# A change to a kernel

A Trainium2 kernel in raw Bass. Each change is traced through the code before it is run; then its result is given, and at the end why.

## The inputs

From the reference program:

~~~python
D_MODEL = 1024
BATCH = 1
SEQ = 1024
DEPTH = 1
D_MIX = D_MODEL
M_HEADS = 4
M_DH = 96
M_W = M_HEADS * M_DH
M_CHUNK = 64
M_CONV = 4
A_HEADS = 6
A_KV = 2
A_DH = 64
A_W = A_HEADS * A_DH
A_KVW = A_KV * A_DH
WINDOW = 128
S_HEADS = 4
S_DH = 64
S_W = S_HEADS * S_DH
S_BLOCK = 128
EPS = 1e-6
SPLITS = (M_W, M_W, M_HEADS, M_HEADS, M_W,
          A_W, A_KVW, A_KVW, A_W,
          S_W, S_W, S_W, S_W)
N_IN = int(sum(SPLITS))
OFFSETS = tuple(int(o) for o in np.cumsum(SPLITS)[:-1])
DEPTH_2 = 2
N_EVEN = (DEPTH_2 + 1) // 2
N_ODD = DEPTH_2 // 2
NSA_HEADS = 8
HEAD_DIM = 64
KV_GROUPS = 2
HEADS_PER_GROUP = NSA_HEADS // KV_GROUPS
N_BRANCH = 3
CMP_BLOCK = 32
CMP_STRIDE = 16
CMP_HIDDEN = 128
SEL_BLOCK = 64
SEL_TOPK = 8
WINDOW_2 = 512
Q_BLOCK = 128
FORCE_BONUS = 1e4
NEG = -1e30
POOL_WIDTH = D_MODEL // 2
POOL_WINDOWS = (2, 4, 8, 16)
POOL_GROUPS = len(POOL_WINDOWS)
POOL_GROUP_DIM = POOL_WIDTH // POOL_GROUPS
NSA_WIDTH = NSA_HEADS * HEAD_DIM
CONV_WIDTH = 31
def setup_inputs(seed=0):
    out = dict(first_inputs(seed))
    for name, value in second_inputs(seed + 1).items():
        if name != "x":
            out[name + "_2"] = value
    return out
def setup_inputs(seed=0):
    import zlib
    import numpy as np
    out = dict(_drawn_inputs(seed))
    spreads = {}
    factors = {'g_post': 2.948,
     'm_conv_b': 6.396,
     'm_b_i': 64.0,
     'm_norm_g': 4.623,
     'm_skip': 7.615,
     'a_sinks': 43.937,
     'cmp_pos_k_2': 29.645,
     'conv_b_pw1_2': 6.078,
     'conv_b_dw_2': 3.332,
     'conv_ln_b_2': 6.388,
     'conv_b_pw2_2': 3.951,
     'cmp_pos_v_2': 3.131}
    for name, (base, spread) in spreads.items():
        noise = np.random.default_rng([zlib.crc32(name.encode()), seed]).standard_normal(out[name].shape)
        drawn = base * np.exp(spread * noise) if base else spread * noise
        out[name] = __import__('jax').numpy.asarray(drawn.astype(out[name].dtype))
    for name, factor in factors.items():
        out[name] = (out[name] * factor).astype(out[name].dtype)
    return out
~~~

## The kernel

This version passes the check below. Parts that the changes do not touch are left out, as marked.

~~~python
import concourse.bass as bass
from concourse import mybir
from contextlib import ExitStack
F32 = mybir.dt.float32
F32R = mybir.dt.float32r
ALU = mybir.AluOpType
ACT = mybir.ActivationFunctionType
AX = mybir.AxisListType
P = 128
S = 1024
D = 1024
KC = D // P
TB = S // P
EPS = 1e-6
# ... lines 15 to 38 left out
SLOT = KC * VGW
(V_C, V_BMOD, V_GPRE, V_GPOST, V_MIX, V_FFN, V_BPW1, V_BDW, V_LNG, V_LNB, V_BPW2) = (
    0, 8, 32, 40, 48, 64, 80, 96, 104, 112, 120)
V_WDW, V_FINAL = 128, 376
V_CW, V_CB, V_NG, V_SKIP, V_PS = 384, 400, 404, 408, 412
V_POS = 416
N_COLS = 448
# ... lines 46 to 49 left out
def build(nc, x, c, w_mod, b_mod, g_pre, g_post, w_in, m_conv_w, m_conv_b, m_wq, m_wk, m_b_i, m_b_f,
# ... lines 51 to 55 left out
    with ExitStack() as ctx:
# ... lines 57 to 65 left out
        def sem(name):
            return ctx.enter_context(nc.semaphore(name))
        A_RING = 4 * KC * S
        A_SC = A_RING + 4 * 2 * SLOT
        A_SMALL = A_SC + 4 * 4 * S
        A_MAIN = A_SMALL + 4352
        A_BIG = A_MAIN + 4 * KC * S
        A_DISTS = A_BIG + 4 * FC * S
        xt = place("xt", [P, KC, S], 0)
        qt = place("qt", [P, N_H, S], 0, F32R)
        ring = place("ring", [P, 2, SLOT], A_RING)
        ring_parts = place("ring_parts", [P, 2, SLOT], A_RING, F32R)
        sc = place("sc", [P, 4, S], A_SC)
        cols = place("cols", [P, N_COLS], A_SMALL)
        ident = place("ident", [P, P], A_SMALL + 1792)
        ones = place("ones", [P, P], A_SMALL + 2304)
        stat = place("stat", [P, 16, 4], A_SMALL + 2816)
        misc = place("misc", [P, 288], A_SMALL + 3072)
        ht = place("ht", [P, KC, S], A_MAIN)
# ... lines 85 to 89 left out
        h_part = [place("h_" + part_, [P, KC, S], A_MAIN + 32768 * p_, F32R) for p_, part_ in enumerate(("high", "low"))]
        w_part = [place("w_" + part_, [P, 2, KC * GC], A_MAIN + 65536 + 16384 * p_, F32R)
                  for p_, part_ in enumerate(("high", "low"))]
        act_part = [place("act_" + part_, [P, 2, 2, S], A_MAIN + 98304 + 16384 * p_, F32R)
                    for p_, part_ in enumerate(("high", "low"))]
# ... lines 95 to 98 left out
        ps = ctx.enter_context(nc.psum_tensor("ps", [P, 4096], F32))
        def bank(b, n=1):
            return ps[:, 512 * b:512 * (b + n)]
        def part(a, shape=None, parts=P):
            n = 1
            for s_ in shape:
                n *= s_
            v = big[0:parts, a:a + n]
            if len(shape) == 2:
                return v.rearrange("p (a b) -> p a b", a=shape[0])
# ... lines 109 to 114 stand in the diff
        mz = part(9216, (M_H, S), M_D)
        cu = place("cu", [M_D, M_H, S], 0)
        mkt = place("mkt", [M_D, M_H, S], 16384)
        mk = part(5120, (TB, M_H, M_D))
        qk = part(8192, (2, M_H, M_D), M_D)
        mu = part(13312, (M_H, S + 3), M_D)
# ... lines 121 to 147 left out
        vb = part(20768, (N_G, P))
        hid = part(21024, (2, N_CMP + 1))
        hbias = part(21152, (2,))
        cdist = part(21156, (TB, N_CMP))
        force = part(21664, (TB, 16))
        imp = part(21792, (16 * 6,))
# ... lines 154 to 160 stand in the diff
        root_sum, root_col = misc[:, 272:280], misc[:, 280:288]
        w2k, w2v = misc[:, 64:192], misc[:, 192:256]
        zp = part(8192, (KC, 2, HALF))
        zc = zp[:, :, :, 0:S // 2]
        flat_sc = sc[:, :, :].rearrange("p a b -> p (a b)")
        tap_tiles = flat_sc[:, 0:3 * CONV_W * 32].rearrange("p (c t n) -> p c t n", c=3, t=CONV_W)
# ... lines 167 to 170 left out
        sum_taps = part(22144, (N_EVEN, KC))
        s = Signals()
        s.w_used = sem("w_used")
        s.par_in = sem("par_in")
        s.x_in = sem("x_in")
        s.small_in = sem("small_in")
        s.const_ok = sem("const_ok")
        s.stage_end = sem("stage_end")
        s.tr_done = sem("tr_done")
        s.tr_free = sem("tr_free")
# ... lines 181 to 186 stand in the diff
        s.rs_made = sem("rs_made")
        s.rs_wide = sem("rs_wide")
        s.sum_done = sem("sum_done")
        s.h_mul = sem("h_mul")
        s.h_hi = sem("h_hi")
        s.h_ok = sem("h_ok")
# ... lines 193 to 274 left out
        s.cmp_hid = sem("cmp_hid")
        s.cmp_h2 = sem("cmp_h2")
        s.cmp_copied = sem("cmp_copied")
        s.pool_d = sem("pool_d")
        s.pool_mm = sem("pool_mm")
        s.mean_done = sem("mean_done")
# ... lines 281 to 290 stand in the diff
        T_YM = len(tiles)
        tiles += [1] * 2
        T_OUT = len(tiles)
        tiles += [1] * 2
        T_NIN = len(tiles)
        NIN_TILES = "kv_c w1 q q w1 k v u u".split()
        tiles += [{"kv_c": 1, "w1": 1, "q": 4, "k": 2, "v": 2, "u": 1}[kind] for kind in NIN_TILES]
        T_POOL = len(tiles)
        tiles += [1]
        T_MIX = len(tiles)
        tiles += [1] * KC
        T_F = []
        T_F.append(len(tiles)); tiles += [1] * G_T
        T_PW1 = len(tiles)
        tiles += [1] * 2 * KC
        T_PW2 = len(tiles)
        tiles += [1] * KC
        T_F.append(len(tiles)); tiles += [1] * G_T
        arrives = [16 * sum(tiles[t % 2:t + 1:2]) for t in range(len(tiles))]
        SPLIT = [T_MIX <= t for t in range(len(tiles))]
        def splits(t):
            return sum(SPLIT[0:t + 1])
        def freed(t):
            if SPLIT[t - 2]:
                return s.w_split, splits(t - 2)
            return s.w_used, t - 1 - splits(t - 2)
        def raw_of(t):
            return ring[:, t % 2, 0:KC * P]
        def parts_of(t):
            return [ring_parts[:, t % 2, KC * P * (1 + p_):KC * P * (2 + p_)] for p_ in range(2)]
        def slot(t, parts=P):
            return ring[0:parts, t % 2, :]
        def tile_of(t, k, n):
            return slot(t)[:, 0:k * n].rearrange("p (k n) -> p k n", k=k)
# ... lines 325 to 366 left out
        def nsa_table():
            units, banks, pieces, turns, rows = [], [0] * 4, 0, 0, 0
            for o, i in enumerate(NSA_ORDER):
                for br, kind in enumerate(("cmp", "win", "sel")):
# ... lines 371 to 408 left out
        N_PAR = 21
# ... lines 410 to 433 left out
        def _(sp):
            def load(dst, src, arrived):
                sp.dma_start(dst, src).then_inc(arrived, 16)
            for half in range(2):
                load(big[:, 4096 * half:4096 * half + 4096].rearrange("p (t d) -> p t d", d=D),
# ... lines 439 to 445 stand in the diff
            load(r0[V_GPRE:V_GPRE + 8, :], g_pre[0].rearrange("(a b) -> a b", b=P), s.par_in)
            load(r0[V_GPOST:V_GPOST + 8, :], g_post[0].rearrange("(a b) -> a b", b=P), s.par_in)
            load(r0[V_MIX:V_MIX + 16, :], mix_norm_2.rearrange("l (a b) -> (l a) b", b=P), s.par_in)
            load(r0[V_FFN:V_FFN + 16, :], ffn_norm_2.rearrange("l (a b) -> (l a) b", b=P), s.par_in)
            load(r0[V_BPW1:V_BPW1 + 16, :], conv_b_pw1_2[0].rearrange("(a b) -> a b", b=P), s.par_in)
            load(r0[V_BDW:V_BDW + 8, :], conv_b_dw_2[0].rearrange("(a b) -> a b", b=P), s.par_in)
            load(r0[V_LNG:V_LNG + 8, :], conv_ln_g_2[0].rearrange("(a b) -> a b", b=P), s.par_in)
            load(r0[V_LNB:V_LNB + 8, :], conv_ln_b_2[0].rearrange("(a b) -> a b", b=P), s.par_in)
            load(r0[V_BPW2:V_BPW2 + 8, :], conv_b_pw2_2[0].rearrange("(a b) -> a b", b=P), s.par_in)
            wdw = conv_w_dw_2[0].rearrange("t (a b) -> (t a) b", b=P)
            load(r1, wdw[0:P, :], s.par_in)
            load(r2[0:120, :], wdw[P:248, :], s.par_in)
            load(r2[120:128, :], final_norm_2.rearrange("(a b) -> a b", b=P), s.par_in)
            sp.wait_ge(s.const_ok, 1)
            load(r3[0:16, 0:96], m_conv_w[0].rearrange("t (a b) -> (t a) b", b=96), s.par_in)
            load(r3[16:20, 0:96], m_conv_b[0].rearrange("(a b) -> a b", b=96), s.par_in)
            load(r3[20:24, 0:96], m_norm_g[0].rearrange("(a b) -> a b", b=96), s.par_in)
            load(r3[24:28, 0:96], m_skip[0].rearrange("(a b) -> a b", b=96), s.par_in)
            load(r3[28:32, :], pool_scale_2[0].rearrange("(a b) -> a b", b=P), s.par_in)
            for i, pos in enumerate((cmp_pos_k_2, cmp_pos_v_2)):
                load(r4[16 * i:16 * i + 16, :], pos[0].rearrange("(i two) d -> i (two d)", two=2), s.par_in)
            load(misc[0:4, 0:1], m_b_i[0].rearrange("(h o) -> h o", o=1), s.small_in)
            load(misc[0:4, 1:2], m_b_f[0].rearrange("(h o) -> h o", o=1), s.small_in)
            load(misc[:, 2:8], a_sinks[0:1, :].to_broadcast([P, A_H]), s.small_in)
            load(w2k[:, 0:64], cmp_k_w2_2[0], s.small_in)
            load(w2k[:, 64:128], cmp_k_w2_2[0], s.small_in)
            load(w2v, cmp_v_w2_2[0], s.small_in)
# ... lines 473 to 478 stand in the diff
                w, at, pairs = tile_of(t, KC, sum(n for _, n in pieces)), 0, []
                for c0, n in pieces:
# ... lines 481 to 488 stand in the diff
            sp.wait_ge(s.mod_done, 1)
            load(qk[:, 0], m_wq[0].rearrange("h d e -> d h e"), s.qk_in)
            load(qk[:, 1], m_wk[0].rearrange("h d e -> d h e"), s.qk_in)
            joined(T_AZ, win_v, ((C_AZ, A_W),))
            joined(T_SZ, win_v, ((C_SZ, S_W),))
# ... lines 494 to 499 left out
            for i in range(2):
                t = T_YM + i
                tile(t, (slot(t, M_D)[:, 0:2048].rearrange("p (k n) -> p k n", k=4),
                         w_out[0][0:M_W, 512 * i:512 * i + 512].rearrange("(k p) n -> p k n", p=M_D)))
            for i in range(2):
                t = T_OUT + i
                tile(t, (tile_of(t, 5, 512), w_out[0][M_W:D, 512 * i:512 * i + 512].rearrange("(k p) n -> p k n", p=P)))
            done = {"w1": 0, "q": 0, "u": 0}
            for at, kind in enumerate(NIN_TILES):
# ... lines 509 to 512 left out
                elif kind == "k":
                    joined(t, nin_v, ((768, 128), (1024, 128)))
                elif kind == "v":
                    joined(t, nin_v, ((896, 128), (1152, 152)))
                elif kind == "u":
                    joined(t, nin_v, ((1304 + 256 * i, 256),))
                elif kind == "q":
# ... lines 520 to 527 left out
            tile(t, (slot(t)[:, 0:512].rearrange("p (g e) -> p g e", g=4), pool_w_2[0].rearrange("g c e -> c g e")))
# ... lines 529 to 532 left out
            def ffn_tiles(l):
# ... lines 534 to 537 left out
                for m in range(2):
                    sp.wait_ge(s.g_out, (J_MIX, J_PW2)[l] + 7 + m)
                tile(t0, (tile_of(t0, KC, GC), gv[:, :, 0:GC]))
                tile(t0 + 1, (tile_of(t0 + 1, KC, GC), uv[:, :, 0:GC]))
                with nc.sync.Fori(0, (G_N - 1) // 2) as i:
                    for r in range(2):
                        for j in range(3):
                            t = t0 + 2 + 3 * r + j
                            sp.wait_ge(s.w_split, i * 6 + (W_S[l] + t - 1 - t0))
                            dst = tile_of(t, KC, GC) if j < 2 else tile_of(t, 2, D)
                            src = ((gv, uv)[j][:, :, bass.ds(i * (2 * GC) + GC * (r + 1), GC)] if j < 2
                                   else dv[:, bass.ds(i * 4 + 2 * r, 2), :])
                            load(dst, src, w_ready[t % 2])
                t = t0 + LAST
                tile(t, (tile_of(t, 2, D), dv[:, FC - 2:FC, :]))
# ... lines 553 to 555 left out
            for i in range(KC):
                for j in range(2):
                    t = T_PW1 + 2 * i + j
                    c0 = (D if j == 0 else 0) + P * i
                    tile(t, (tile_of(t, KC, P), p1_v[:, :, c0:c0 + P]))
            for i in range(KC):
                t = T_PW2 + i
                if i < 2:
                    sp.wait_ge((s.gate_out, s.up_out)[i], N_PW + KC)
                tile(t, (tile_of(t, KC, P), p2_v[:, :, P * i:P * i + P]))
            ffn_tiles(1)
            with nc.sync.Fori(0, TB // 2) as i:
                for j in range(2):
                    sp.wait_ge(s.out_ready, i * 2 + (j + 1))
                    sp.dma_start(out[0].rearrange("(t p) d -> p t d", p=P)[:, bass.ds(i * 2 + j, 1), :],
                                 sc[:, j:j + 1, :]).then_inc(out_done[j], 16)
            for j in range(2):
                sp.wait_ge(out_done[j], 16 * TB // 2)
        @block.tensor
        def _(pe):
            mm = pe.matmul
            def need(t):
                pe.wait_ge(w_ready[t % 2], arrives[t])
# ... lines 579 to 582 left out
            def feature_chunk(j, w, kk, src, m, norm=None, between=None):
                o = group(j)
                for half in range(2):
                    if half and between is not None:
                        between()
                    for k in range(kk):
                        if norm is not None and half == 0:
                            pe.wait_ge(s.h_ok, H_OK[norm] + k + 1)
                        last = mm(o[0:m, 512 * half:512 * half + 512], w(k), src(k)[:, 512 * half:512 * half + 512],
                                  start=k == 0, stop=k == kk - 1)
                last.then_inc(s.g_out, 1)
# ... lines 594 to 608 stand in the diff
                last.then_inc(s.tr_done, 1)
            def spread(n):
                pe.wait_ge(s.rs_made, n + 1)
                for t in range(TB):
                    last = mm(ps[:, 3072 + P * t:3072 + P * t + P], root_col[:, t:t + 1].to_broadcast([P, P]), ident[:, :],
                              start=True, stop=True)
                last.then_inc(s.rs_wide, 1)
            def norm_sum(n):
                pe.wait_ge(s.sq_used, 8 * n + 8)
                for t in range(TB):
                    last = mm(ps[:, 3072 + t:3073 + t], sc[:, 2, P * t:P * t + P], ones[:, 0:1], start=True, stop=True)
                last.then_inc(s.sum_done, 1)
# ... lines 621 to 631 stand in the diff
            def wide(t, n, c0, m, count, norm=None):
                w = tile_of(t, KC, n)
                for i in range(count):
                    feature_chunk(j[0], lambda k: w[:, k, c0 + m * i:c0 + m * i + m], KC, hs, m,
                                  norm if i == 0 else None)
                    j[0] += 1
            def tokens(t, n, c0, m, per, stride):
                w = tile_of(t, KC, n)
                for i in range(TB // per):
                    o = group(j[0])
                    for b in range(per):
                        for k in range(KC):
                            last = mm(o[:, stride * b:stride * b + m], ht[:, k, P * (per * i + b):P * (per * i + b) + P],
# ... lines 645 to 647 left out
            def gates_turned():
                pe.wait_ge(g_free[0], (J_IN + 4) // 2 + 1)
                for g in range(2):
                    for t in range(TB):
                        last = pe.transpose(ps[0:4, 2048 + 1024 * g + P * t:2048 + 1024 * g + P * t + P],
                                            gi[:, t, 4 * g:4 * g + 4], ident[:, :])
                last.then_inc(s.gates_up, 1)
            def rows_turned():
                pe.wait_ge(s.rows_d, 1)
                for t in range(TB):
                    pe.transpose(ps[:, 2048 + P * t:2048 + P * t + P], sc[:, 0, P * t:P * t + P], ident[:, :])
                for h in range(M_H):
                    last = mm(ps[:, 3072 + TB * h:3072 + TB * h + TB], selr[:, h, :], mrow[:, 2, :], start=True, stop=True)
                last.then_inc(s.rowcols, 1)
            def filled(n):
# ... lines 663 to 671 left out
                last = mm(bank(6 + f % 2)[0:m, :], tile_of(t, KC, width)[:, k, m * c_:m * c_ + m],
                          ht[:, k, 512 * (f % 2):512 * (f % 2) + 512], start=k == 0, stop=k == KC - 1)
# ... lines 674 to 695 left out
            for n in range(2 * M_H):
# ... lines 697 to 702 left out
                for half in range(2):
                    last = mm(ps[0:M_D, 1024 * (n % 2) + 512 * half:1024 * (n % 2) + 512 * half + 512],
# ... lines 705 to 707 left out
            for t in range(TB):
                if t >= 2:
                    pe.wait_ge(s.ktok_copied, t - 1)
                for h in range(M_H):
                    last = mm(ps[:, 2048 + 512 * (t % 2) + M_D * h:2048 + 512 * (t % 2) + M_D * h + M_D],
# ... lines 713 to 716 left out
            for t in range(TB):
                for h in range(M_H):
                    mm(ps[:, P * h:P * h + P], mkt[:, h, P * t:P * t + P], mq[:, h, P * t:P * t + P],
                       start=True, stop=True)
                for h in range(M_H):
                    last = mm(ps[:, 512 + P * h:512 + P * h + P], selr[:, h, :], sc[0:4, 1, P * t:P * t + P],
# ... lines 723 to 728 left out
                for h in range(M_H):
                    mm(ps[:, 2048 + 97 * h:2048 + 97 * h + 97], mq[:, h, P * t:P * t + P], ct[:, h, :],
                       start=True, stop=True)
                for h in range(M_H):
                    mm(ps[0:M_D, 1024 + 97 * h:1024 + 97 * h + 97], mk[:, t, h, :], mv[:, t, h, :],
# ... lines 734 to 736 left out
                for h in range(M_H):
                    last = mm(ps[:, 2560 + 97 * h:2560 + 97 * h + 97], sc[:, 3 * (t % 2), P * h:P * h + P],
# ... lines 739 to 979 left out
            def split_mm(o, part_, w, rows, start, stop):
                return mm(o, w, rows, start=start and part_ == 0, stop=stop and part_ == 2)
            def gates_and_ups(l, i, group_, norm=None):
                q = 3 * group_ - 1 if group_ else 0
                n = N_F[l] + 2 * group_
                for kind in range(2):
# ... lines 986 to 995 left out
                    for k, m, half in order:
                        if norm is not None and kind == 0 and m + half == 0:
                            pe.wait_ge(s.h_ok, H_OK[norm] + k + 1)
                        for p_, (wp_, rp_) in enumerate(PASSES):
# ... lines 1000 to 1003 left out
            def downs(l, i, group_, after):
# ... lines 1005 to 1009 left out
                for c_ in range(KC):
# ... lines 1011 to 1014 left out
                    for half in range(2):
                        for k in range(2):
                            for p_, (wp_, rp_) in enumerate(PASSES):
# ... lines 1018 to 1034 left out
            def tap_sums(c_, parity):
                n = PE_CONV[c_]
                for t in range(CONV_W):
                    plane, m = (t + parity) % 2, (t + parity) // 2
                    for i in range(4):
                        rows = slice(32 * i, 32 * i + 32)
                        j_ = t % 4
                        last = mm(bank(4 * parity + i)[32 * j_:32 * j_ + 32, :], tap_tiles[rows, c_, t, :],
                                  zp[rows, n, plane, m:m + 512], start=t < 4, stop=t >= CONV_W - 4)
                last.then_inc(s.conv_out, 1)
            def fold(c_, parity):
                pe.wait_ge(s.conv_taken, 2 * c_ + 2 - parity)
                for i in range(4):
                    last = mm(bank(4 * parity)[32 * i:32 * i + 32, :], stacked, quarter_sums[4 * parity + i],
# ... lines 1049 to 1051 left out
            for c_, n in enumerate(PE_CONV):
# ... lines 1053 to 1062 left out
            for k in range(KC):
# ... lines 1064 to 1067 left out
                for half in range(2):
                    last = mm(bank(2 + half), ones[:, :], zc[:, k, half, :], start=k == 0, stop=k == KC - 1)
# ... lines 1070 to 1080 left out
            for t in range(TB):
                if t >= 2:
                    pe.wait_ge(s.out_ready, t - 1)
                for k in range(KC):
                    last = pe.transpose(ps[:, 1024 * (t % 2) + P * k:1024 * (t % 2) + P * k + P],
                                        ht[:, k, P * t:P * t + P], ident[:, :])
                last.then_inc(s.ft_done, 1)
        @block.scalar
        def _(a):
            f = a.activation
            chained = [0]
            def chain(ins):
# ... lines 1093 to 1100 stand in the diff
                f(sc[:, k % 2, :], src[:, k, :], ACT.Square).then_inc(s.sq_ready, 1)
            def root(n, eps=EPS):
# ... lines 1103 to 1112 stand in the diff
                a.wait_ge(s.h_mul, k + 1)
                f(ht[:, k, :], ht[:, k, :], ACT.Identity, bias=misc[:, 16 + k:17 + k]).then_inc(s.h_ok, 1)
            def copy_out(j, jobs):
                for outs, m, per, stride, pieces, funcs, scale in jobs:
                    a.wait_ge(s.g_out, j + 1)
                    src = bank(2 * (j % 2), 2)[0:m, :]
                    for i, (o, func) in enumerate(zip(outs, funcs)):
# ... lines 1120 to 1129 left out
            a.dma_start(x_kept, xt[:, :, :]).then_inc(s.x_spilled, 16)
            w8 = A_D ** -0.5
            cp = lambda o, fn=ACT.Copy, sc_=1.0, m=P: ([o], m, 0, 0, None, [fn], sc_)
            def silu(h):
                a.wait_ge(s.conv_done, h + 1)
                f(cu[:, h, :], cu[:, h, :], ACT.Silu, bias=cols[0:M_D, V_CB + h:V_CB + h + 1]).then_inc(s.cu_ok, 1)
            copied = [0]
            def fill_copies(upto):
                while copied[0] < upto // 8:
# ... lines 1139 to 1141 left out
                    f(o, bank(6 + n % 2)[0:m, :], ACT.Copy).then_inc(s.fill_free, 1)
# ... lines 1143 to 1145 left out
            copy_out(J_IN + 1, [([mv[:, 2 * i:2 * i + 2, :, 0:M_D], gi[:, 2 * i:2 * i + 2, :]], P, 2, 512,
                                 [(0, M_W), (M_W, VGW)], [ACT.Copy] * 2, 1.0) for i in range(4)])
# ... lines 1148 to 1163 left out
            for n in range(2 * M_H):
                a.wait_ge(s.qk_done, n + 1)
                dst = mq[:, n, :] if n < M_H else mkt[:, n - M_H, :]
                f(dst, ps[0:M_D, 1024 * (n % 2):1024 * (n % 2) + 1024], ACT.Copy,
# ... lines 1168 to 1170 left out
            for t in range(TB):
# ... lines 1172 to 1180 left out
                f(intra, ps[:, 2560:2560 + 388], ACT.Copy).then_inc(s.mintra, 1)
# ... lines 1182 to 1184 left out
            for h in range(M_H):
                ins = f(mz[:, h, :], mz[:, h, :], ACT.Silu)
            ins.then_inc(s.mz_ok, 1)
            for h in range(M_H):
                f(cu[:, h, :], cu[:, h, :], ACT.Copy, scale=cols[0:M_D, V_SKIP + h:V_SKIP + h + 1])
# ... lines 1190 to 1193 left out
            for z, count in ((az, 3), (sz, 2)):
                for i in range(count):
                    f(z[:, i, :], z[:, i, :], ACT.Silu)
# ... lines 1197 to 1200 left out
            jobs += [([av[:, 2 * i:2 * i + 2, :], sv[:, 2 * i:2 * i + 2, :]], P, 2, 512, [(0, A_KVW), (A_KVW, A_W)],
                      [ACT.Copy] * 2, 1.0) for i in range(4)]
            assert copy_out(J_ATT, jobs) == J_OUT
            stage(a, "attention_in")
            def copy_pt(n, un):
# ... lines 1206 to 1210 left out
                f(sc[0:e, 2 + n % 2, 0:P * blocks], ps[0:e, 2048:2048 + P * blocks], ACT.Copy).then_inc(s.pt_copied, 1)
            def soft_attention(units, n0):
                N = len(units)
                for i in range(N + LAG):
                    if i < N:
# ... lines 1216 to 1219 left out
                        f(r[:, 3:4], misc[:, 2 + un.h:3 + un.h], ACT.Exp, bias=r[:, 0:1])
# ... lines 1221 to 1223 left out
                    for f_ in range(YM_AT(i) // M_H, YM_AT(i + 1) // M_H):
                        a.wait_ge(s.ym_out, f_ + 1)
                        f(ht[:, f_ // 2, 512 * (f_ % 2):512 * (f_ % 2) + 512], bank(2 + f_ % 2), ACT.Copy)\
# ... lines 1227 to 1244 left out
            f(ht[:, KC - 1, 512:1024], bank(3), ACT.Copy).then_inc(s.ym_copied, 1)
# ... lines 1246 to 1248 left out
            a.dma_start(xt[:, :, :], x_kept).then_inc(s.x_back, 16)
# ... lines 1250 to 1258 left out
            a.dma_start(x_kept, xt[:, :, :]).then_inc(s.x_spilled, 16)
            root(2)
            stage(a, "x_1")
            def queries(j, i):
# ... lines 1263 to 1266 left out
                f(qt[0:64, i, :], src[0:64, :], ACT.Copy, scale=N_D ** -0.5 / n_slope(i)).then_inc(s.q_high, 1)
                f(qt[64:128, 4 + i, :], src[64:128, :], ACT.Copy, scale=N_D ** -0.5 / n_slope(i + 4)).then_inc(s.q_high, 1)
# ... lines 1269 to 1314 left out
            def n_copies(un):
                for m, (_, blocks) in enumerate(un.pieces):
# ... lines 1317 to 1320 left out
                    f(pt[:, 512 * (p_ % 4):512 * (p_ % 4) + P * blocks],
                      ps[:, 2048 + 512 * (t % 2):2048 + 512 * (t % 2) + P * blocks], ACT.Copy).then_inc(s.n_copied, 1)
            for step in range(N_NSA + 6):
                if step < N_NSA:
                    n_exps(nsa_units[step])
                if step == N_NSA:
                    a.dma_start(xt[:, :, :], x_kept).then_inc(s.x_back, 16)
                if 0 <= step - 2 < N_NSA:
                    n_copies(nsa_units[step - 2])
                if step - 6 in nsa_last:
# ... lines 1331 to 1333 left out
                    f(no[:, :, P * NSA_ORDER[i]:P * NSA_ORDER[i] + P],
                      bank(4 + t % 2).rearrange("p (c t) -> p c t", c=4), ACT.Copy).then_inc(s.n_copied, 1)
            stage(a, "mixer_attended")
            def high(t):
                a.wait_ge(w_ready[t % 2], arrives[t])
                f(parts_of(t)[0], raw_of(t), ACT.Copy).then_inc(s.w_hi, 1)
            def norm_high(norm, k):
                a.wait_ge(s.h_mul, H_MUL[norm] + k + 1)
                f(h_part[0][:, k, :], sc[:, k % 2, :], ACT.Copy).then_inc(s.h_hi, 1)
            for k in range(4):
                f(h_part[0][:, k, :], no[:, k, :], ACT.Copy).then_inc(s.m_hi, 1)
            for g in range(4):
                a.wait_ge(s.pool_mm, g + 1)
                f(h_part[0][:, 4 + g, :], ps[:, 2048 + 1024 * (g % 2):3072 + 1024 * (g % 2)], ACT.Copy,
                  scale=cols[:, V_PS + g:V_PS + g + 1]).then_inc(s.m_hi, 1)
            a.wait_ge(s.m_ok, 8)
            stage(a, "mixer_turned")
            def product_squares(n, t0, j0):
                for k in range(KC):
# ... lines 1353 to 1357 left out
                    square(n, k, xt)
                root(n)
# ... lines 1360 to 1363 left out
            def gates(l, i, group_):
                for m in range(2):
# ... lines 1366 to 1369 left out
                    f(sc[:, m, :], bank(2 * m, 2), ACT.Silu).then_inc(s.gate_free, 1)
            def ffn(l, norm):
# ... lines 1372 to 1377 left out
                for k in range(KC):
                    a.wait_ge(s.down_free, N_DOWN[l] + 8 * (G_N - 1) + k + 1)
                    square(norm + 1, k, xt)
                root(norm + 1)
            a.nop().then_inc(s.gate_free, 1)
# ... lines 1383 to 1389 left out
            for n in range(KC):
# ... lines 1391 to 1394 left out
                f(sg, bank(0, 2), ACT.Sigmoid, bias=cols[:, V_BPW1 + 8 + n:V_BPW1 + 9 + n]).then_inc(s.gate_free, 1)
# ... lines 1396 to 1398 left out
            for c_, n in enumerate(PE_CONV):
                for turn, parity in enumerate((1, 0)):
# ... lines 1401 to 1403 left out
                    for i in range(4):
                        last = f(quarter_sums[4 * parity + i], bank(4 * parity + i), ACT.Copy)
                    last.then_inc(s.conv_taken, 1)
                for turn, parity in enumerate((1, 0)):
                    a.wait_ge(s.fold_out, 2 * c_ + turn + 1)
                    f(zc[:, n, parity, :], bank(4 * parity), ACT.Identity,
                      bias=cols[:, V_BDW + n:V_BDW + n + 1]).then_inc(s.zc_ok_pe, 1)
            stage(a, "convolved")
            planes = lambda row: row.rearrange("p (two m) -> p two m", two=2)
            for k in range(KC):
                a.wait_ge(s.xc_done, k + 1)
                if k >= 2:
                    a.wait_ge(s.sq_used, 8 * 5 + k - 1)
                f(planes(sc[:, k % 2, :]), zc[:, k], ACT.Square).then_inc(s.sq_ready, 1)
            high(T_PW2)
            high(T_PW2 + 1)
            root(5, LN_EPS)
            for k in range(KC):
                a.wait_ge(s.h_mul, H_MUL[5] + k + 1)
                shift, gain = cols[:, V_LNB + k:V_LNB + k + 1], cols[:, V_LNG + k:V_LNG + k + 1]
                f(planes(h_part[0][:, k, :]), zc[:, k], ACT.Silu, bias=shift, scale=gain)
                if k >= 2:
                    a.wait_ge(s.h_ok, H_OK[5] + k - 1)
                f(planes(sc[:, k % 2, :]), zc[:, k], ACT.Silu, bias=shift, scale=gain).then_inc(s.h_hi, 1)
# ... lines 1428 to 1432 left out
            for t in range(TB):
# ... lines 1434 to 1436 left out
                f(sc[:, t % 2, :], bank(2 * (t % 2), 2), ACT.Copy).then_inc(s.out_ready, 1)
        @block.vector
        def _(v):
            tt, ts, stt = v.tensor_tensor, v.tensor_scalar, v.scalar_tensor_tensor
            mul, add, sub, mx = ALU.mult, ALU.add, ALU.subtract, ALU.max
            chained = [0]
            def chain(ins):
                chained[0] += 1
                ins.then_inc(s.dve_chain, 1)
                v.wait_ge(s.dve_chain, chained[0])
# ... lines 1447 to 1450 left out
            v.nop().then_inc(s.up_free, 1)
            for _ in range(KC):
                v.nop().then_inc(s.down_free, 1)
            def sum_square(n, k):
                if k == 0:
                    return
                v.wait_ge(s.sq_ready, 8 * n + k + 1)
                if k == 1:
                    tt(sc[:, 2, :], sc[:, 0, :], sc[:, 1, :], add).then_inc(s.sq_used, 2)
                else:
                    v.wait_ge(s.sq_used, 8 * n + k)
                    tt(sc[:, 2, :], sc[:, 2, :], sc[:, k % 2, :], add).then_inc(s.sq_used, 1)
            def added_and_squared(n, put):
                for k in range(KC + 1):
                    if k < KC:
# ... lines 1466 to 1501 stand in the diff
            def convolved(h):
                jm = J_IN + (h + 4 if h else 0)
                v.wait_ge(g_free[jm % 2], jm // 2 + 1)
                w = lambda t: cols[0:M_D, V_CW + 4 * t + h:V_CW + 4 * t + h + 1]
                chain(ts(cu[:, h, :], mu[:, h, 0:S], w(0), None, mul))
                for t in range(1, M_CONV):
                    ins = stt(cu[:, h, :], mu[:, h, t:t + S], w(t), cu[:, h, :], mul, add)
# ... lines 1509 to 1520 left out
            ts(hr(0), ps[0:4, 2048:3072], misc[0:4, 0:1], None, add)
            ts(hr(1), ps[0:4, 3072:4096], misc[0:4, 1:2], None, add).then_inc(s.rows_a, 1)
            v.wait_ge(s.rows_b, 1)
            chain(stt(hr(3), hr(1), 0.0, hr(2), ALU.min, sub))
# ... lines 1525 to 1545 left out
            for t in range(TB):
# ... lines 1547 to 1555 left out
                for h in range(M_H):
                    stt(ct[:, h, :], ct[:, h, :], car[0:M_D, h, t:t + 1], ps[0:M_D, 1024 + 97 * h:1121 + 97 * h], mul, add)
                v.wait_ge(s.mintra, t + 1)
                for h in range(M_H):
                    last = stt(mv[:, t, h, :], ps[:, 2048 + 97 * h:2145 + 97 * h], rc[:, t, 32 + h:33 + h],
# ... lines 1561 to 1567 left out
            chain(stt(f0, hn[:, :, M_D], -1.0, hn[:, :, M_D], mul, mx))
            chain(tt(m0, m0, rc[:, :, 64:68], mx))
            chain(v.reciprocal(f1, f0))
# ... lines 1571 to 1573 left out
            v.tensor_reduce(f2, sqs, AX.X, add).then_inc(s.ms_sum, 1)
            v.wait_ge(s.ms_root, 1)
            chain(v.reciprocal(f1, f3))
            tt(hn[:, :, 0:M_D], hn[:, :, 0:M_D], over(f1), mul).then_inc(s.ht_ready, 1)
            v.wait_ge(s.mz_ok, 1)
            for n in range(2 * M_H):
# ... lines 1580 to 1583 left out
                stt(tmp, ps[0:M_D, 2048 + 512 * (n % 2):2560 + 512 * (n % 2)], cols[0:M_D, V_NG + h:V_NG + h + 1],
# ... lines 1585 to 1594 left out
            def divided(n, un):
# ... lines 1596 to 1599 left out
                chain(v.reciprocal(r[:, 2:3], r[:, 1:2]))
                ts(row, row, r[:, 2:3], None, mul).then_inc(s.e_done, 1)
            def selection(i, g):
# ... lines 1603 to 1605 left out
                chain(v.tensor_reduce(i0, pp[:, 4:68].rearrange("p (j n) -> p j n", n=4)[:, :, 0:3], AX.X, add))
                chain(tt(i1, pp[:, 7:68:4], pp[:, 3:64:4], add))
                chain(stt(i0, i1, 0.5, i0, mul, add))
# ... lines 1609 to 1611 left out
                chain(ts(rep, rep, -2e38, NEG, ALU.is_gt, mul))
# ... lines 1613 to 1654 left out
            def second_parts(k):
                j = J_OUT + k
                v.wait_ge(s.g_out, j + 1)
                tt(ht[:, k, :], bank(2 * (j % 2), 2), ht[:, k, :], add).then_inc(g_free[j % 2], 1)
# ... lines 1659 to 1662 left out
            def first_added(k):
                chain(stt(ht[:, k, :], ht[:, k, :], misc[:, 48 + k:49 + k], bank(6, 2), mul, mul))
                tt(xt[:, k, :], xt[:, k, :], ht[:, k, :], add).then_inc(s.x_add, 1)
# ... lines 1666 to 1746 left out
            def n_outs(un):
# ... lines 1748 to 1756 left out
                else:
# ... lines 1758 to 1764 left out
                    if un.kind == "sel" and un.g == 1:
                        v.wait_ge(s.o_taken, 6 * un.o + 6)
                        v.nop().then_inc(s.o_made, 1)
# ... lines 1768 to 1781 left out
            for g in range(4):
                v.wait_ge(s.m_hi, 5 + g)
                stt(h_part[1][:, 4 + g, :], ps[:, 2048 + 1024 * (g % 2):3072 + 1024 * (g % 2)],
                    cols[:, V_PS + g:V_PS + g + 1], h_part[0][:, 4 + g, :].bitcast(F32), mul, sub).then_inc(s.m_ok, 1)
# ... lines 1786 to 1804 left out
            def split_tile(l, i, q):
                t = T_F[l] + q
                v.wait_ge(w_ready[t % 2], i * 48 + arrives[t])
# ... lines 1808 to 1823 left out
            def add_down(l, i, group_, k):
                v.wait_ge(s.down_out, i * 16 + (N_DOWN[l] - 8 + 8 * group_ + k + 1))
                v.wait_ge(s.down_free, i * 16 + (N_DOWN[l] + 8 * (group_ - 1) + k + 1))
                tt(xt[:, k, :], bank(2 * (k % 4), 2), xt[:, k, :], add).then_inc(s.down_free, 1)
# ... lines 1828 to 1848 left out
            def ffn(l, norm, gain):
# ... lines 1850 to 1864 left out
                added_and_squared(norm + 1, lambda k: add_down(l, 0, G_N - 1, k))
                root(norm + 1)
# ... lines 1867 to 1872 left out
            pair = cols[:, V_WDW:V_WDW + 16 * N_ODD].rearrange("p (m two n) -> p m two n", two=2, n=KC)
            tt(sum_taps[:, 0:N_ODD, :], pair[:, :, 0, :], pair[:, :, 1, :], add)
            v.tensor_copy(sum_taps[:, N_ODD, :], cols[:, V_WDW + 16 * N_ODD:V_WDW + 16 * N_ODD + KC])
            chain(v.tensor_reduce(stacked, ident[:, :].rearrange("p (i b) -> p b i", i=4), AX.X, add))
            for c_, n in enumerate(PE_CONV):
                ins = tt(tap_tiles[:, c_], stacked.unsqueeze(1).to_broadcast([P, CONV_W, 32]),
                         cols[:, V_WDW + n:V_WDW + 8 * CONV_W:8].unsqueeze(2).to_broadcast([P, CONV_W, 32]), mul)
# ... lines 1880 to 1882 left out
            tap = lambda t, n: cols[:, V_WDW + 8 * t + n:V_WDW + 8 * t + n + 1]
            def gated(n):
# ... lines 1885 to 1887 left out
                stt(halves, bank(2, 2).rearrange("p (m two) -> p m two", two=2), cols[:, V_BPW1 + n:V_BPW1 + n + 1],
# ... lines 1889 to 1894 left out
            def convolve(n, steps):
# ... lines 1896 to 1898 left out
                for t in steps:
                    if t == 0:
                        chain(differences(n, later))
                        chain(ts(acc, odd[:, 0:512], sum_taps[:, 0, n:n + 1], cols[:, V_BDW + n:V_BDW + n + 1], mul, add))
                    elif t < N_EVEN:
                        chain(stt(acc, odd[:, t:t + 512], sum_taps[:, t, n:n + 1], acc, mul, add))
                    elif t == N_EVEN:
                        chain(stt(other_, later[:, 0:512], tap(1, n), acc, mul, add))
                        paired(stt(acc, even[:, 1:513], tap(2, n), acc, mul, add))
                    else:
                        m = t - N_EVEN
                        e = (m + 1) % N_EVEN
                        if m < N_ODD:
                            paired(stt(other_ if m < N_ODD - 1 else out[:, 1, :], later[:, m:m + 512], tap(2 * m + 1, n),
                                       other_, mul, add))
                        ins = stt(acc if m < N_EVEN - 1 else out[:, 0, :], even[:, e:e + 512], tap(2 * e, n), acc, mul, add)
# ... lines 1915 to 1935 left out
            added_and_squared(5, lambda k: stt(zc[:, k], planes(bank(2, 2)), -1.0 / D, zc[:, k], mul, add)
# ... lines 1937 to 1939 left out
            root(5)
# ... lines 1941 to 1948 left out
            def put_biased(k, src):
                back = xt[:, k, :].rearrange("p (m two) -> p two m", two=2)
                return stt(back, src.rearrange("p (two m) -> p two m", two=2), cols[:, V_BPW2 + k:V_BPW2 + k + 1], back,
# ... lines 1952 to 1956 left out
            scaled(xt, V_FINAL, ht)
        @block.gpsimd
        def _(g):
            chained = [0]
            def chain(ins):
                chained[0] += 1
                ins.then_inc(s.pool_chain, 1)
                g.wait_ge(s.pool_chain, chained[0])
# ... lines 1965 to 1971 stand in the diff
            dist = ht[:, 0, 0:256]
            chain(g.iota(dist, [[-1, 256]], base=P, channel_multiplier=1, allow_small_or_imprecise_dtypes=True))
            for h in range(A_H):
                o = swa_bias[:, 256 * h:256 * h + 256]
                chain(g.tensor_scalar(o, dist, -a_slope(h), 0.0, ALU.mult, ALU.add))
# ... lines 1977 to 1988 left out
            for i, un in enumerate(stick_units):
# ... lines 1990 to 2016 left out
            ta = ht[:, 0:2, :].rearrange("p a b -> p (a b)")
            tb = flat_ht[:, 1056:2096]
            chain(g.memset(ta[:, 0:16], 0.0))
            chain(g.memset(tb[:, 0:16], 0.0))
            for gi_ in range(4):
# ... lines 2022 to 2028 left out
                tw = misc[:, 256:256 + w]
# ... lines 2030 to 2033 left out
            g.nop().then_inc(s.pool_d, 1)
# ... lines 2035 to 2042 left out
_INS = ["x", "c", "w_mod", "b_mod", "g_pre", "g_post", "w_in", "m_conv_w", "m_conv_b", "m_wq", "m_wk", "m_b_i", "m_b_f",
# ... lines 2044 to 2047 left out
_OUTS = [((1, S, D), "float32")]
def kernel(**inputs):
# ... lines 2050 to 2059 left out
    for i, (shape, dtype) in enumerate(_OUTS):
# ... lines 2061 to 2065 left out
~~~

## The check

Each version is built for the chip and then run in the instruction-level simulator with its race detector on. The run must end, and the outputs must be finite and agree with the reference within bounds. A version can fail by a data race, a semaphore race, a deadlock, NaN or inf, wrong values, a read of memory that it has not written, or a refusal by the build. The simulator fills memory that was never written with NaN and refuses most reads of bytes that still belong to an earlier tile.

## Change 1, to the kernel above

~~~diff
--- before.py
+++ after.py
@@ -109,6 +109,9 @@
             if len(shape) == 3:
                 return v.rearrange("p (a b c) -> p a b c", a=shape[0], b=shape[1])
             return v
+        flat_ht = ht[:, :, :].rearrange("p a b -> p (a b)")
+        mod_at = [ring[:, 0, 0:3 * D], ring[:, 1, 0:3 * D], flat_ht[:, 4096:4096 + 3 * D], flat_ht[:, 1024:1024 + 3 * D],
+                  ring[:, 0, 0:3 * D], ring[:, 1, 0:3 * D], flat_ht[:, 4096:4096 + 3 * D], part(3136, (3 * D,))]
         mod_sum = part(KC * D, (3 * D,))
         az = part(0, (3, S))
         sz = part(3072, (2, S))
@@ -154,7 +157,6 @@
         psum_p = part(21888, (2, 68))
         pw_rc = part(22024, (16,))
         den = part(22040, (4, 4))
-        flat_ht = ht[:, :, :].rearrange("p a b -> p (a b)")
         crow = flat_ht[:, 2112:2624].rearrange("p (g n) -> p g n", g=2)
         oacc = flat_ht[:, 2624:3648].rearrange("p (i n) -> p i n", i=2)
         pt = sc[:, 2:4, :].rearrange("p a b -> p (a b)")
@@ -181,6 +183,9 @@
         s.cols_ok = sem("cols_ok")
         s.c_act = sem("c_act")
         s.mod_done = sem("mod_done")
+        s.par_up = sem("par_up")
+        s.mod_used = sem("mod_used")
+        s.mod_read = sem("mod_read")
         s.sq_ready = sem("sq_ready")
         s.sq_used = sem("sq_used")
         s.rs_ready = sem("rs_ready")
@@ -281,10 +286,11 @@
         s.xc_done = sem("xc_done")
         s.ft_done = sem("ft_done")
         s.out_ready = sem("out_ready")
+        mod_in = [sem("mod_in%d" % i) for i in range(4)]
         w_ready = [sem("w_ready0"), sem("w_ready1")]
         g_free = [sem("g_free0"), sem("g_free1")]
         out_done = [sem("out_done0"), sem("out_done1")]
-        tiles = [1] * 8
+        tiles = []
         T_IN = len(tiles)
         T_MVG, T_MU, T_MZ, T_AZ, T_SZ, T_AQ, T_AK, T_SQ, T_AV = range(T_IN, T_IN + 9)
         tiles += [1, 1, 1, 1, 1, 6, 2, 1, 2]
@@ -439,7 +445,7 @@
                      x[0].rearrange("(t p) d -> p t d", p=P)[:, 4 * half:4 * half + 4, :], s.x_in)
             def rows(v, n, w=P):
                 return v.rearrange("(a b) -> a b", b=w)
-            pr = sc[:, 0:1, :].rearrange("p a b -> p (a b)")
+            pr = sc[:, 3:4, :].rearrange("p a b -> p (a b)")
             r0, r1, r2, r3, r4 = (pr[:, P * i:P * i + P] for i in range(5))
             load(r0[V_C:V_C + 8, :], c[0].rearrange("(a b) -> a b", b=P), s.par_in)
             load(r0[V_BMOD:V_BMOD + 24, :], b_mod[0].rearrange("(a b) -> a b", b=P), s.par_in)
@@ -473,6 +479,8 @@
             def tile(t, *pairs):
                 if t >= 2:
                     sp.wait_ge(*freed(t))
+                else:
+                    sp.wait_ge(*((s.mod_used, 5), (s.mod_read, 1))[t])
                 for dst, src in pairs:
                     load(dst, src, w_ready[t % 2])
             def joined(t, src, pieces):
@@ -481,8 +489,12 @@
                     pairs.append((w[:, :, at:at + n], src[:, :, c0:c0 + n]))
                     at += n
                 tile(t, *pairs)
-            for k in range(8):
-                tile(k, (slot(k)[:, 0:3 * D], w_mod[0][k * P:(k + 1) * P, :]))
+            for k in range(KC):
+                if k == 7:
+                    sp.wait_ge(s.tr_done, KC)
+                elif k >= 4:
+                    sp.wait_ge(s.mod_used, k - 3)
+                load(mod_at[k], w_mod[0][k * P:(k + 1) * P, :], mod_in[k % 4])
             joined(T_MVG, win_v, ((C_MVG, VGW),))
             joined(T_MU, win_v, ((C_MU, M_W),))
             joined(T_MZ, win_v, ((C_MZ, M_W),))
@@ -594,15 +606,16 @@
             def used():
                 pe.drain().then_inc(s.w_used, 1)
             pe.wait_ge(s.const_ok, 2)
-            pe.wait_ge(s.par_in, 16 * N_PAR)
-            for i, (n, o) in enumerate(((128, 0), (128, 128), (128, 256), (32, V_CW), (32, V_POS))):
-                last = pe.transpose(ps[:, o:o + n], sc[0:n, 0, P * i:P * i + P], ident[0:n, 0:n])
-            last.then_inc(s.tr_done, 1)
             pe.wait_ge(s.x_in, 32)
             for k in range(KC):
                 b = 2 + 2 * (k % 2)
                 if k >= 2:
                     pe.wait_ge(s.tr_free, k - 1)
+                if k == 3:
+                    pe.wait_ge(s.par_in, 16 * N_PAR)
+                    for i, (n, o) in enumerate(((128, 0), (128, 128), (128, 256), (32, V_CW), (32, V_POS))):
+                        last = pe.transpose(ps[:, o:o + n], sc[0:n, 3, P * i:P * i + P], ident[0:n, 0:n])
+                    last.then_inc(s.par_up, 1)
                 for t in range(TB):
                     last = pe.transpose(ps[:, 512 * b + P * t:512 * b + P * t + P],
                                         big[:, D * t + P * k:D * t + P * k + P], ident[:, :])
@@ -621,11 +634,15 @@
                 if n:
                     spread(n)
             norm_sum(0)
-            pe.wait_ge(s.w_used, KC)
+            pe.wait_ge(s.mod_used, 5)
             for n in range(24):
-                last = mm(ps[:, 512 + n:513 + n], mod_sum[:, P * n:P * n + P], ones[:, 0:1], start=True, stop=True)
-            last.then_inc(s.mod_done, 1)
-            spread(0)
+                mm(ps[:, 512 + n:513 + n], mod_sum[:, P * n:P * n + P], ones[:, 0:1], start=True, stop=False)
+            for k in range(5, KC):
+                pe.wait_ge(mod_in[k % 4], 16 * (k // 4 + 1))
+                for n in range(24):
+                    last = mm(ps[:, 512 + n:513 + n], mod_at[k][:, P * n:P * n + P], misc[:, 8 + k:9 + k],
+                              start=False, stop=k == KC - 1)
+                last.then_inc((s.mod_read, s.mod_done)[k == KC - 1], 1)
             stage(pe, "loaded")
             hs = lambda k: ht[:, k, :]
             j = [J_IN]
@@ -1093,8 +1110,6 @@
                 chained[0] += 1
                 ins.then_inc(s.act_chain, 1)
                 a.wait_ge(s.act_chain, chained[0])
-            a.wait_ge(s.cols_ok, 1)
-            f(misc[:, 8:16], cols[:, V_C:V_C + 8], ACT.Silu).then_inc(s.c_act, 1)
             def square(n, k, src):
                 if 8 * n + k >= 2:
                     a.wait_ge(s.sq_used, 8 * n + k - 1)
@@ -1103,10 +1118,16 @@
                 a.wait_ge(s.sum_done, n + 1)
                 f(root_sum, ps[:, 3072:3072 + TB], ACT.Sqrt, bias=eps, scale=1.0 / D).then_inc(s.rs_ready, 1)
             for k in range(KC):
-                a.wait_ge(s.tr_free, k + 1)
-                if k == 0:
-                    a.wait_ge(s.tr_done, 1)
-                square(0, k, xt)
+                b = 2 + 2 * (k % 2)
+                a.wait_ge(s.tr_done, k + 1)
+                f(xt[:, k, :], bank(b, 2), ACT.Copy)
+                if k >= 2:
+                    a.wait_ge(s.sq_used, k - 1)
+                f(sc[:, k % 2, :], bank(b, 2), ACT.Square).then_inc(s.sq_ready, 1)
+                a.nop().then_inc(s.tr_free, 1)
+                if k == 3:
+                    a.wait_ge(s.cols_ok, 1)
+                    f(misc[:, 8:16], cols[:, V_C:V_C + 8], ACT.Silu).then_inc(s.c_act, 1)
             root(0)
             stage(a, "loaded")
             for k in range(KC):
@@ -1466,36 +1487,38 @@
                         put(k)
                     if k >= 1:
                         sum_square(n, k - 1)
-            v.wait_ge(s.tr_done, 1)
+            def root(n):
+                v.wait_ge(s.rs_ready, n + 1)
+                v.reciprocal(root_col, root_sum).then_inc(s.rs_made, 1)
+                v.wait_ge(s.rs_wide, n + 1)
+            v.wait_ge(s.par_up, 1)
             v.tensor_copy(cols[:, :], ps[:, 0:N_COLS]).then_inc(s.cols_ok, 1)
-            def turned(k):
-                v.wait_ge(s.tr_done, k + 2)
-                v.tensor_copy(xt[:, k, :], bank(2 + 2 * (k % 2), 2)).then_inc(s.tr_free, 1)
-            added_and_squared(0, turned)
+            def weighed(k):
+                v.wait_ge(mod_in[k % 4], 16 * (k // 4 + 1))
+                if k == 0:
+                    v.wait_ge(s.c_act, 1)
+                    ts(mod_sum, mod_at[k], misc[:, 8:9], None, mul).then_inc(s.mod_used, 1)
+                else:
+                    v.wait_ge(s.mod_used, k)
+                    stt(mod_sum, mod_at[k], misc[:, 8 + k:9 + k], mod_sum, mul, add).then_inc(s.mod_used, 1)
+            for k in range(KC):
+                sum_square(0, k)
+                if k in (3, 5):
+                    weighed(k // 2 - 1)
+            weighed(2)
+            root(0)
+            weighed(3)
+            weighed(4)
             v.wait_ge(s.cols_ok, 1)
             v.wait_ge(s.small_in, 96)
-            v.wait_ge(s.c_act, 1)
-            for k in range(KC):
-                v.wait_ge(w_ready[k % 2], arrives[k])
-                w = slot(k)[:, 0:3 * D]
-                if k == 0:
-                    ts(mod_sum, w, misc[:, 8:9], None, mul).then_inc(s.w_used, 1)
-                else:
-                    v.wait_ge(s.w_used, k)
-                    stt(mod_sum, w, misc[:, 8 + k:9 + k], mod_sum, mul, add).then_inc(s.w_used, 1)
             v.tensor_scalar(misc[:, 56:62], misc[:, 2:8], -1.0, None, mul)
             v.wait_ge(s.mod_done, 1)
             chain(tt(misc[:, 16:40], ps[:, 512:536], cols[:, V_BMOD:V_BMOD + 24], add))
             stt(misc[:, 40:48], misc[:, 24:32], 1.0, cols[:, V_GPRE:V_GPRE + 8], add, mul)
             tt(misc[:, 48:56], misc[:, 32:40], cols[:, V_GPOST:V_GPOST + 8], mul)
-            def root(n):
-                v.wait_ge(s.rs_ready, n + 1)
-                v.reciprocal(root_col, root_sum).then_inc(s.rs_made, 1)
-                v.wait_ge(s.rs_wide, n + 1)
             def scaled(src, g0, dst, gains=cols, made=s.h_ok):
                 for k in range(KC):
                     stt(dst[:, k, :], src[:, k, :], gains[:, g0 + k:g0 + k + 1], bank(6, 2), mul, mul).then_inc(made, 1)
-            root(0)
             stage(v, "loaded")
             scaled(xt, 40, ht, misc, s.h_mul)
             v.wait_ge(s.x_spilled, 16)
@@ -1965,7 +1988,7 @@
             def select(o, pattern, op, fill, base, mult):
                 return g.affine_select(out=o, in_=o, pattern=pattern, compare_op=op, fill=fill, base=base,
                                        channel_multiplier=mult)
-            g.memset(sc[:, 0, 384:512], 0.0).then_inc(s.const_ok, 1)
+            g.memset(sc[:, 3, 384:512], 0.0).then_inc(s.const_ok, 1)
             g.memset(ones[:, :], 1.0)
             chain(g.memset(ident[:, :], 0.0))
             select(ident[:, :], [[-1, P]], ALU.not_equal, 1.0, 0, 1).then_inc(s.const_ok, 1)
~~~

### Trace

1. The diff, hunk by hunk.
   - Names: `flat_ht` moves up. `mod_at` gives eight 3072-float homes: ring slots 0 and 1, `flat_ht[4096:7168]`, `flat_ht[1024:4096]`, the first three again, then `part(3136)` of `big`.
   - Semaphores: `par_up`, `mod_used`, `mod_read` and four `mod_in` are new. `tiles` loses its eight leading entries.
   - SP: parameter rows move from `sc` row 0 to row 3. `tile(0)` and `tile(1)` get waits. The w_mod loads go to `mod_at`.
   - PE: the parameter transposes move inside the k loop at k == 3. The modulation becomes a 24-column sum plus products for k = 5..7. `spread(0)` goes.
   - ACT: it now copies `xt` and squares from PSUM, with `a.nop()` on `tr_free`. The Silu of c moves to after k == 3.
   - DVE: `root` moves up, `weighed(k)` replaces the old loop, and `root(0)` sits between `weighed(2)` and `weighed(3)`.
   - Pool: its memset moves to `sc` row 3.

2. Do the w_mod homes collide? Loads 0..3 go to ring 0, ring 1, `flat_ht[4096:7168]` and `flat_ht[1024:4096]`. Load 4 reuses ring 0 after `mod_used` 1, load 5 ring 1 after 2, and load 6 the first `flat_ht` home after 3. These are the completions of `weighed(0)`, `weighed(1)` and `weighed(2)`. Load 7 writes `big[3136:6208]`, where x lay, after `tr_done` 8; the eight groups of PE transposes that read x have then ended. `mod_sum` starts at 8192 and is clear of it. Pool's `dist` is `ht[:, 0, 0:256]`, below 1024. The homes are ordered on the printed lines.

3. Do the semaphore counts on `mod_in` hold? `mod_in[k % 4]` reaches 16 with load k < 4 and 32 with load k + 4. Load 4 is issued only after `mod_used` 1, which follows the DVE wait for 16 on `mod_in[0]`, so no mixture can meet that wait. The same holds for 5 and 6. For `mod_in[3]`, load 7 waits for `tr_done` 8 only, not for `weighed(3)`. Loads 3 and 7 can therefore both be in flight on one semaphore while DVE waits for 16, and early engine increments of load 7 could fill the count. The Trainium skill's DMA page warns of exactly this for two DMAs in flight on one semaphore. It is a possible ambiguity.

4. Tile renumbering: T_IN is 0, and `arrives` is built from the new list. `tile(0)` waits for `mod_used` 5 (ring 0 last read by `weighed(4)`), and `tile(1)` for `mod_read` 1 (the k = 5 products, the last readers of ring 1). `tile(2)` waits for `w_used` 1, which is now the first PE `used()`. Parity is unchanged because eight entries left. This agrees.

5. Parameter rows: SP writes `sc` row 3, and Pool's memset of columns 384..511 precedes the r3 loads through `const_ok` 1. PE waits for `par_in` at k == 3 and writes bank 0. DVE waits for `par_up` and copies `cols`. ACT squares use rows 0 and 1, and DVE sums in row 2. Row 3 has no other early printed user.

6. ACT's loop: for k = 0 it waits for `tr_done` 1, copies banks 2-3 into `xt`, squares them, and then issues `a.nop().then_inc(s.tr_free, 1)`. PE at k = 2 waits for `tr_free` 1 and overwrites banks 2-3. Is the nop a completion signal for the Square? The Trainium skill's PSUM page states that a nop's increment can fire while an earlier engine instruction is still in flight, and that the increment belongs on the engine instruction. Nothing else orders PE's k = 2 transposes after the ACT reads: `sq_ready` is on the Square, but PE does not wait on it here. On the chip this is an open hazard; how the detector treats a nop is not shown.

7. Who widens the first root? `norm_sum(n)` ends with `if n:` / `spread(n)`, so `norm_sum(0)` only forms the sum and increments `sum_done`. In the old code the separate line `spread(0)` followed the modulation; it waited for `rs_made` 1 and ended with `last.then_inc(s.rs_wide, 1)`. The change removes that line. Does any added line take its place? The new PE sequence is `norm_sum(0)`, `pe.wait_ge(s.mod_used, 5)`, 24 products, the k = 5..7 products, then `stage`. None of them increments `rs_wide`.

8. Following DVE by hand: k = 0..7 of `sum_square(0, k)`, with `weighed(0)` at k = 3 and `weighed(1)` at k = 5, then `weighed(2)`, leaving `mod_used` at 3. All inputs arrive: squares from ACT, `c_act` after `cols_ok`, loads 0..2. `sq_used` reaches 8, PE's `norm_sum(0)` runs, ACT's `root(0)` gives `rs_ready` 1. DVE then enters `root(0)`: reciprocal, `rs_made` 1, and `v.wait_ge(s.rs_wide, 1)`.

9. PE at that moment stands at `pe.wait_ge(s.mod_used, 5)`. `mod_used` is 3; the fourth and fifth increments are `weighed(3)` and `weighed(4)`, which stand after `root(0)` on DVE. DVE needs `rs_wide` 1, and its only printed source is `spread` on PE. Could a later `spread(1)` supply it? It lies past PE's blocked wait and itself needs `rs_made` 2. So PE waits on DVE and DVE on PE. SP also stays at `tile(0)` for `mod_used` 5. The stop does not depend on timing.

10. A further fault behind the stop: the 24 products with `start=True, stop=False` write adjacent columns of bank 1. Each start clears the written-bits of the whole bank over its quadrants, by the Trainium skill's PSUM page. After n = 23 only column 23 keeps its bit, so the k = 5 products with `start=False` overwrite columns 0..22 and the sum of k = 0..4 is lost there. On the chip that would give wrong modulation.

11. Weighing: the wrong sums of step 10 are never reached. The nop on `tr_free` is a possible earlier report, but it depends on timing or on how the detector reads a nop. The missing `rs_wide` increment stops PE and DVE on every schedule. The forecast is a deadlock at DVE's first `root(0)`, with a race report on the transposed banks as the main alternative.

Verdict before the run: it deadlocks (chance of passing: 2 in 100).

### Result

The version failed with a data race.

~~~text
PsumBankConflict: PSUM bank conflict (core 0): PE WRITE(ps) and the earlier Activation READ(ps) both use PSUM bank 2, partitions 0-31, and nothing orders them: the earlier instruction is Activation instruction #2 and engine PE is only synchronized with Activation instructions through #0.
Prior Instruction I-10012 : ACT Activation out=[dt.float32@sc_53_set:[[4096, 128], [1, 1024]]] in=[dt.float32@ps_set+1024:[[4096, 128], [1, 1024]], 0, 1, 0] func=ActivationFunctionType.Square  update:S[sq_ready]++1
Current Instruction I-427 :  PE Matmult wait:S[tr_free]>=1 out=[dt.float32@ps_set+1024:[[4096, 128], [1, 128]]] in=[dt.float32@ident_55_set:[[128, 128], [1, 128]], dt.float32@big_60_set+256:[[22528, 128], [1, 128]]] start_tensor_calc=True stop_tensor_calc=True is_transpose=True tile_size=(128, 128) tile_position=(0, 0) 
~~~

## Trying a fix

Step 6 found it: PE I-427, wait `tr_free` 1, rewrites bank 2 while ACT I-10012, Activation #2, the Square, is unordered, PE being synchronized only through #0. `tr_free` must sit on the last bank read. Steps 3, 7 and 10 name three further faults, mended too.

~~~diff
--- before.py
+++ after.py
@@ -493,4 +493,5 @@
                 if k == 7:
                     sp.wait_ge(s.tr_done, KC)
+                    sp.wait_ge(mod_in[3], 16)
                 elif k >= 4:
                     sp.wait_ge(s.mod_used, k - 3)
@@ -635,7 +636,8 @@
                     spread(n)
             norm_sum(0)
+            spread(0)
             pe.wait_ge(s.mod_used, 5)
             for n in range(24):
-                mm(ps[:, 512 + n:513 + n], mod_sum[:, P * n:P * n + P], ones[:, 0:1], start=True, stop=False)
+                mm(ps[:, 512 + n:513 + n], mod_sum[:, P * n:P * n + P], ones[:, 0:1], start=n == 0, stop=False)
             for k in range(5, KC):
                 pe.wait_ge(mod_in[k % 4], 16 * (k // 4 + 1))
@@ -1121,9 +1123,8 @@
                 b = 2 + 2 * (k % 2)
                 a.wait_ge(s.tr_done, k + 1)
-                f(xt[:, k, :], bank(b, 2), ACT.Copy)
                 if k >= 2:
                     a.wait_ge(s.sq_used, k - 1)
                 f(sc[:, k % 2, :], bank(b, 2), ACT.Square).then_inc(s.sq_ready, 1)
-                a.nop().then_inc(s.tr_free, 1)
+                f(xt[:, k, :], bank(b, 2), ACT.Copy).then_inc(s.tr_free, 1)
                 if k == 3:
                     a.wait_ge(s.cols_ok, 1)
~~~

The Copy now reads the banks last and carries `tr_free`, covering the Square before it. `spread(0)` needs only `rs_made` 1, reached after `weighed(2)`, so DVE can go on. One start clears bank 1 once and the other 23 columns overwrite. Load 7 follows load 3's full count. The main risks are a conflict in left-out lines over the new homes and the simulator's handling of the 23 columns without a start; both look modest. Chance of passing: 77 in 100.

The patched version stopped with an error in the simulator.

~~~text
RuntimeError: I-582: start=False matmul into ps outside an open accumulation group in that PSUM bank (none started, already stopped, or the data belongs to another group): missing start=True?
~~~

### A second try, on top of the first

The first fault is gone: the bank conflict no longer shows, and the run passes `spread(0)`. The patch for step 10 fell short. With `start=n == 0`, only column 512 of `ps` opens an accumulation group in bank 1. The next product, n = 1, writes column 513 with `start=False`, and the simulator refuses it because the open group belongs to other data; I-582 is likely that product. `start=True` on all 24 columns before the later products is no cure either, since each start clears the bank's bits. What is needed is one group at a time: each column's start, then its products for k = 5, 6, 7, with the stop on the last, before the next column starts. So n becomes the outer loop and the three load waits precede it. `mod_read` and `mod_done` go on column 23's products for k = 5 and 7.

~~~diff
--- before.py
+++ after.py
@@ -638,12 +638,13 @@
             spread(0)
             pe.wait_ge(s.mod_used, 5)
-            for n in range(24):
-                mm(ps[:, 512 + n:513 + n], mod_sum[:, P * n:P * n + P], ones[:, 0:1], start=n == 0, stop=False)
             for k in range(5, KC):
                 pe.wait_ge(mod_in[k % 4], 16 * (k // 4 + 1))
-                for n in range(24):
+            for n in range(24):
+                mm(ps[:, 512 + n:513 + n], mod_sum[:, P * n:P * n + P], ones[:, 0:1], start=True, stop=False)
+                for k in range(5, KC):
                     last = mm(ps[:, 512 + n:513 + n], mod_at[k][:, P * n:P * n + P], misc[:, 8 + k:9 + k],
                               start=False, stop=k == KC - 1)
-                last.then_inc((s.mod_read, s.mod_done)[k == KC - 1], 1)
+                    if n == 23 and k != 6:
+                        last.then_inc((s.mod_read, s.mod_done)[k == KC - 1], 1)
             stage(pe, "loaded")
             hs = lambda k: ht[:, k, :]
~~~

Each column's group now closes before the next start, and a later start clears bits, not finished sums. `mod_read` reaches 1 on the last product that reads ring slot 1, so `tile(1)` stays safe. Loads 5 to 7 never wait for `mod_read` or `mod_done`, so the earlier PE waits cannot close a cycle. The remaining risk is a conflict over the new homes or row 3 in left-out lines, which the stopped run may not have reached. Chance of passing: 84 in 100.

The patched version passed the check.

One reading in the second try was wrong. Counted from I-427 in the first message, with one number for each PE instruction and each wait and one more for the added SP wait, I-582 is not the first n == 1 product but the n == 1 product for k == 7. The product before it, column 0 for k == 7, carries `stop=True`, which fits the "already stopped" of the message. By this count the simulator had taken the 23 columns without a start, and the early stop was the fault.

The pass shows the four mends working together; no run tested the `mod_in[3]` wait or `spread(0)` alone, and the patched version was not run on a chip. It cures the fault: the Copy carries `tr_free` behind the Square. It gives up an overlap: PE waits for loads 5 to 7 before its first product, and `tile(1)` now waits for them too. Load 7 also waits for load 3.

## Why change 1 failed

The rule that decides the first message is on the Trainium skill's PSUM page: a nop is a sequencer instruction, and its increment can fire while the engine instruction before it is still in flight. In the starting kernel DVE's `tensor_copy` carried `tr_free` itself, and ACT squared `xt`, not PSUM. A chip could be harmed too: the same page gives a PSUM collision as an error with mostly wrong data for the reader.

The second message has another rule. Here the simulator takes these products with `start=False` only inside a group that is open in that bank. The PSUM page describes one start per bank, with later groups on other columns overwriting where the bits are clear, as an idiom that works on the chip, and there a stop has no observable effect. By the count above, the simulator refused the first product after column 0's stop, not the idiom itself. A single stop on the last product might have sufficed; no run tried it. For this second message the regrouping therefore answers a rule of the check, not a fault of the chip. A column finished before the next start satisfies both, because a start clears bits and leaves finished sums in place.

The trace in hindsight. Step 6 had the fault whole: the nop, the rule, the pair, and that nothing else orders it. Step 11 went wrong, calling it a report that depends "on timing or on how the detector reads a nop". It assumed without checking that a race needs an unlucky schedule. The check fails accesses that nothing orders, and step 6 had already said nothing ordered these. Program order also decided it: PE's k = 2 transposes stand before `norm_sum(0)` and the wait for `mod_used` 5, so the conflict is met before the stop.

The stop of steps 7 to 9 reads correctly: `if n:` left `rs_wide` unraised for n = 0 while DVE waited in `root(0)`. No run showed it. The patched version calls `spread(0)` after `norm_sum(0)`. It mends step 10's lost sums by finishing each column before the next start, and step 3's shared semaphore by making load 7 wait for 16 on `mod_in[3]`; neither fault was seen in a run as such.

To carry over. When a change moves the release of a PSUM bank onto a nop behind the reading activation, with no wait or drain of that engine between them, treat the bank as still being read. An unordered pair that PE reaches before a deadlock is the failure to forecast.
